# A change to a kernel

A Trainium2 kernel in raw Bass. Each change is traced through the code before it is run; then its result is given, and at the end why.

## The inputs

From the reference program:

~~~python
D_MODEL = 1024
BATCH = 1
SEQ = 256
DEPTH = 1
HEAD_DIM = 64
RWKV_HEADS = 12
RWKV_WIDTH = RWKV_HEADS * HEAD_DIM
DECAY_LORA = 64
ICLR_LORA = 64
GATE_LORA = 128
ATTN_GROUPS = ((128, 1), (512, 4), (2048, 16))
HEADS_PER_GROUP = 4
ATTN_HEADS = HEADS_PER_GROUP * len(ATTN_GROUPS)
ATTN_WIDTH = ATTN_HEADS * HEAD_DIM
ATTN_OUT_WIDTH = HEADS_PER_GROUP * HEAD_DIM
ATTN_BLOCK = 128
ROPE_THETA = 10000.0
D_FF = -(-8 * D_MODEL // (3 * 256)) * 256
SHIFT_WIDTH = 3 * RWKV_WIDTH + DECAY_LORA + ICLR_LORA + GATE_LORA
IN_WIDTH = SHIFT_WIDTH + 3 * ATTN_WIDTH + 2 * D_MODEL
NORM_EPS = 1e-6
GN_EPS = 64e-5
DEPTH_2 = 2
HEAD_DIM_2 = D_MODEL // 16
NSA_HEADS = 8
NSA_KV_GROUPS = 2
FOX_HEADS = 4
MOBA_HEADS = 4
MIX_WIDTH = (NSA_HEADS + FOX_HEADS + MOBA_HEADS) * HEAD_DIM_2
ROPE_DIM = HEAD_DIM_2 // 4
ROPE_THETA_2 = 500000.0
CMP_LEN = 32
CMP_STRIDE = 16
CMP_HIDDEN = 4 * HEAD_DIM_2
SLC_LEN = 64
SLC_TOPN = 8
WIN = 512
MOBA_BLOCK = 256
MOBA_TOPK = 3
QBLOCK = 128
def setup_inputs(seed=0):
    out = dict(first_inputs(seed))
    for name, value in second_inputs(seed + 1).items():
        if name != "x":
            out[name + "_2"] = value
    return out
def setup_inputs(seed=0):
    import zlib
    import numpy as np
    out = dict(_drawn_inputs(seed))
    spreads = {}
    factors = {'g_post_mix': 3.297,
     'w2': 8.0,
     'k_k': 3.583,
     'k_a': 2.856,
     'lnx_w': 4.956,
     'lnx_b': 8.0,
     'g_pre_ffn': 2.757,
     'g_post_ffn': 4.017,
     'norm_g_2': 3.259,
     'b_ada_2': 5.547,
     'fox_fbias_2': 64.0,
     'cmp_pos_2': 6.478}
    for name, (base, spread) in spreads.items():
        noise = np.random.default_rng([zlib.crc32(name.encode()), seed]).standard_normal(out[name].shape)
        drawn = base * np.exp(spread * noise) if base else spread * noise
        out[name] = __import__('jax').numpy.asarray(drawn.astype(out[name].dtype))
    for name, factor in factors.items():
        out[name] = (out[name] * factor).astype(out[name].dtype)
    return out
~~~

## The kernel

This version passes the check below. Parts that the changes do not touch are left out, as marked.

~~~python
import math
from contextlib import ExitStack
import numpy as np
import concourse.bass as bass
from concourse import mybir
F32 = mybir.dt.float32
F32R = mybir.dt.float32r
I32 = mybir.dt.int32
ACT = mybir.ActivationFunctionType
ALU = mybir.AluOpType
AX = mybir.AxisListType
P = 128
D = 1024
S = 256
NT = S // P
KD = D // P
# ... lines 17 to 21 left out
RW = 768
PAIRS = RW // P
# ... lines 24 to 56 left out
def constants():
# ... lines 58 to 65 left out
    row, col = i[:, None], i[None, :]
# ... lines 67 to 99 left out
    ang = (np.arange(S, dtype=np.float32)[None, :] * inv[i % half][:, None]).astype(np.float32)
# ... lines 101 to 176 left out
FIRST = 4
# ... lines 178 to 193 left out
    def settle(self):
        self.engine.wait_ge(self.sem, self.base + self.n)
def wait(engine, sem, value):
    if isinstance(value, int) and value <= 0:
        return
    engine.wait_ge(sem, value)
def build(nc, T, out):
    with ExitStack() as ctx:
        def sb(name, shape, dt=F32):
# ... lines 203 to 208 left out
        xn = sb("xn", [P, NT, D])
# ... lines 210 to 220 left out
        row = sb("row", [P, D])
        mod = sb("mod", [P, 72])
        mod_sums = sb("mod_raw", [P, 3 * 72 + 4])
        mod_raw, mod_raw_layers = mod_sums[:, 0:216].rearrange("p (l n) -> p l n", l=3), mod_sums[:, 72:220]
        mod_scale = sb("mod_scale", [P, 3, KD])
        mod_gate = sb("mod_gate", [P, 3, KD])
        stat = sb("stat", [P, 48])
# ... lines 228 to 234 left out
        c2_row = sb("c2_row", [P, D])
        sums = sb("ada_sums", [P, 2, 4])
        ARENA = 24064
        with nc.sbuf_tensor("split", [P, 18432], F32R) as split:
            pass
        arena = sb("arena", [P, ARENA])
        h_hi, h_lo = (split[:, a:a + 2048].rearrange("p (k n) -> p k n", k=KD) for a in (0, 2048))
# ... lines 242 to 245 left out
        bank = [psum[:, b, :] for b in range(8)]
# ... lines 247 to 254 left out
        def PR(name, a=0, b=None):
            at, w = PARAM_AT[name]
            return params[:, at + a:at + (w if b is None else b)]
# ... lines 258 to 260 left out
        def places(start, *widths):
            out = []
            for w in widths:
                out.append(arena[:, start:start + w])
                start += w
            assert start <= ARENA, start
            return out
        shifted, sgw, iclr, gate1, o1 = places(0, 5120, 1536, 1536, 1536, 512)
# ... lines 269 to 271 left out
        qk1, v1, p1, pt1 = places(Z2, 3072, 1536, 2 * 1152, 1152)
# ... lines 273 to 275 left out
        xy0, xy1, inv_n, inv_w, nw, kt, bt, scores0, scores1, vkb0, avk0, kr0 = places(
# ... lines 277 to 284 left out
        norm_kk = arena[:, Z2 + 4608:Z2 + 6144]
        dev, sq = places(Z2 + 6656, 1536, 1536)
        sig, merged = arena[:, Z2:Z2 + 4096], arena[:, Z2 + 4096:Z2 + 6144]
        ytmp = arena[:, Z2 + 6144:Z2 + 6656].rearrange("p (b n) -> p b n", b=2)
        xn_flat = xn[:].rearrange("p t n -> p (t n)")
        kk = xn_flat[:, 0:1536]
# ... lines 291 to 298 left out
        krs = [[a.rearrange("p (h k n) -> p h k n", h=2, k=2) for a in pair]
               for pair in ((kr0[:, 0:512], kr0[:, 512:1024]), (xn_flat[:, 1536:2048], rot_flat))]
        ada_tile = arena[:, 18304:22400].rearrange("p (b n) -> p b n", b=4)
        c_row = arena[:, 22400:23424]
        ada_head = arena[:, 0:16 * D].rearrange("p (b n) -> p b n", b=16)
        raw_all = raw[:].rearrange("p a n -> p (a n)")
        h1_hi, h1_lo = (split[:, a:a + 2048].rearrange("p (k n) -> p k n", k=KD) for a in (5120, 7168))
# ... lines 306 to 312 stand in the diff
        o2 = arena[:, 12288:14336]
        pb, pt = places(14336, 6 * 384, 4 * 384)
        zb, lf8 = places(18432, 1024, 256)
        v2 = v2.rearrange("p (t n) -> p t n", t=NT)
        zb = zb.rearrange("p (i j g c) -> p i j g c", i=2, j=16, g=2)
# ... lines 318 to 324 left out
        cmp_side = arena[:, 19712:23808]
        ident = K("ident")
        s_params, s_const, s_x, s_lora, s_layers, s_c = (sem(n + "_loaded") for n in ("params", "const", "x", "lora", "layers", "c"))
# ... lines 328 to 332 left out
        apart_full = [sem(f"apart{b}_full") for b in range(4)]
        apart_used = sem("apart_used")
# ... lines 335 to 353 left out
        c_ready = sem("c_ready")
        mod_ready = sem("mod_ready")
# ... lines 356 to 367 left out
        bank_full = sem("bank_full")
        fin_read = sem("fin_read")
        x_ready = sem("x_ready")
        fss_ready = sem("fss_ready")
# ... lines 372 to 426 left out
        pass_done = sem("pass_done")
# ... lines 428 to 508 left out
        def _(sp):
            sp.dma_start(params[:], T["params"]).then_inc(s_params, 16)
            released = [None, None]
            def load(g, src, release):
                if released[0]:
                    wait(sp, *released[0])
                n = src.shape[-1]
                sp.dma_start(ring[:, g % 2, 0:n], src).then_inc(slot_full[g % 2], 16)
                released[:] = [released[1], release]
            def ffn_split(g, f, done=None):
                up, dn = 2 * FC * f, FC * f
                def step(c, i=0):
                    sp.wait_ge(up_low, up + 2 * (c - 1) + 2 * i)
                    sp.dma_start(ring[:, (g + c) % 2], T["up"][FC * f + c + i]).then_inc(slot_full[(g + c) % 2], 16)
                    sp.wait_ge(dn_low, dn + c - 1 + i)
                    sp.dma_start(ring_down[:, c % 2], T["down"][FC * f + c + i]).then_inc(down_full[c % 2], 16)
                    if f < ADA_FFNS:
                        m = ADA_PER_FFN * f + c - 2
                        for q in range(4):
                            sp.wait_ge(apart_used, 32 + 4 * (m - 1) + q + 1 + 4 * i)
                            sp.dma_start(ada_slot[:, q], T["ada"][ADA1_CHUNKS - FIRST + m + i, :, q * D:(q + 1) * D]).then_inc(apart_full[q], 16)
                for c in range(2):
                    load(g + c, T["up"][FC * f + c], (up_low, up + 2 * (c + 1)))
                wait(sp, down_done, FC * f)
                if done is not None:
                    sp.wait_ge(bank_full, done)
                for c in range(2):
                    sp.dma_start(ring_down[:, c], T["down"][FC * f + c]).then_inc(down_full[c], 16)
                with sp.Fori(0, FC - 3, 2) as i:
# ... lines 538 to 541 left out
            sp.dma_start(c_row, T["c"].broadcast_to([P, D])).then_inc(s_c, 16)
            sp.dma_start(x[:], T["x"].rearrange("p (t n) -> p t n", t=NT)).then_inc(s_x, 16)
            for b in range(len(HEAD) - 1):
                sp.dma_start(ada_head[:, HEAD[b]:HEAD[b + 1]].rearrange("p b n -> p (b n)"), T["ada_head"][:, HEAD[b] * D:HEAD[b + 1] * D]).then_inc(head_full[b], 16)
                if b == 4:
                    sp.dma_start(const[:], T["const"]).then_inc(s_const, 16)
            g = G_MIX1
# ... lines 549 to 554 stand in the diff
                    if r >= 0:
                        ada_row(r)
                if c == 1:
                    sp.dma_start(early[:, 0:EARLY_N], T["early"]).then_inc(s_lora, 16)
                    sp.wait_ge(c_ready, 1)
                    sp.dma_start(c2_row[:], T["c_2"].broadcast_to([P, D])).then_inc(s_c, 16)
# ... lines 561 to 578 stand in the diff
                ffn_split(g, 1 + 2 * l)
                g += FC
                for c, part in enumerate(IN2_ORDER):
                    a, w = IN2_AT[part], 8 * IN2_WIDTHS[part]
                    used = (cm_full, 48 + 16 * l + 4 * (part + 1)) if part < 4 else (tm_full, 4 + 4 * l + 2 * (part - 3))
                    load(g + c, T["in2"][l, :, a:a + w], used)
                    if c == 1:
                        sp.wait_ge(down_done, FC * (2 + 2 * l))
                        sp.dma_start(side, T["cmp1"][2 * l + 1]).then_inc(side_loaded, 16)
                        sp.wait_ge(apart_used, 32 + 4 * ADA_PER_FFN * (2 * l + 2))
                        sp.dma_start(cmp_side, T["cmp1"][2 * l]).then_inc(cmp_loaded, 16)
                sp.wait_ge(cmp_full, l + 1)
                sp.dma_start(side, T["w_out2"][2 * l + 1]).then_inc(side_loaded, 16)
                load(g + 6, T["w_out2"][2 * l], (bank_full, DONE_MIX2 + PER_LAYER_DONE * l + 3))
                sp.wait_ge(o_ready, 8 * (l + 1))
                sp.dma_start(now[:], T["layers"][l + 1]).then_inc(s_layers, 16)
                ffn_split(g + MIX2_CHUNKS, 2 + 2 * l, DONE_MIX2 + PER_LAYER_DONE * l + 4)
            sp.wait_ge(s_layers, 16 * (LAYERS + 1))
            for t in range(NT):
                sp.wait_ge(y_ready, t + 1)
                sp.dma_start(out[:, t], xn[:, t]).then_inc(s_out, 16)
            sp.wait_ge(s_out, 16 * NT)
        @block.tensor
        def _(pe):
# ... lines 603 to 606 left out
            def transposes(n, t):
                for q in range(2):
                    pe.wait_ge(xn_ready, 3 * n + 1 + (t and 1 + q))
                    for k in range(4 * q, 4 * q + 4):
                        last = pe.transpose(bank[t if q else 6 + t][:, (k % 4) * P:(k % 4 + 1) * P], xn[:, t, k * P:(k + 1) * P], ident)
                    last.then_inc(ht_full, 1)
            def gate_row(n, column, part=range(KD)):
                if part[0] == 0:
                    wait(pe, fin_read, 4 * n)
                for k in part:
                    last = mm(bank[2 + k // 4][:, (k % 4) * P:(k % 4 + 1) * P], column[:, k:k + 1].broadcast_to([P, P]), ident,
                              start=True, stop=True)
                if part[-1] == KD - 1:
                    last.then_inc(row_full, 1)
            def hand_over(n, column, mods, behind_ffn):
                pe.wait_ge(mod_ready, mods)
# ... lines 623 to 628 left out
                gate_row(n, column, range(6, KD))
# ... lines 630 to 632 left out
            def ffn_split(f, n):
                def up_first():
                    def block(h, terms, last_term=False):
                        for j in range(4):
                            dst = bank[4 + j // 2][:, (j % 2) * S:(j % 2 + 1) * S]
                            for k in range(4):
                                a, kt_ = slice(k * 512 + j * P, k * 512 + j * P + P), 4 * h + k
                                for n, (w, r) in enumerate(terms):
                                    last = mm(dst, w[:, h, a], r[:, kt_], start=(kt_ == 0 and j % 2 == 0 and n == 0 and not last_term and h == 0 and w is up_hi),
                                              stop=(last_term and kt_ == KD - 1), skip_group_check=True)
# ... lines 643 to 697 left out
            def tile(table, base, j, w, dst=None):
                wait(pe, cm_evac, since(base, j - 1))
# ... lines 700 to 704 left out
            def rotate(table, base, rbase, j):
# ... lines 706 to 709 left out
                wait(pe, rope_used, since(rbase, r - 1))
                mm(bank[6 + r % 2][:, 0:S], K(kind), raw[:, q % 3, 1:S + 1], start=True, stop=True).then_inc(rope_full, 1)
            def first_projection():
# ... lines 713 to 716 left out
                for j in range(len(T1)):
                    wait(pe, cm_evac, since(0, j - 1))
# ... lines 719 to 774 left out
            def attention1():
                def heads(i):
                    return [((4 * g + i) // 2, half(i % 2), (4 * g + i) * HD) for g in range(3)]
                def qk(i):
                    wait(pe, s1_max, i)
# ... lines 780 to 790 left out
                for i in range(4):
                    pe.wait_ge(s1_prob, i + 1)
                    wait(pe, s1_tr, 3 * i)
# ... lines 794 to 806 left out
                    wait(pe, s1_o, i)
# ... lines 808 to 811 left out
            def rwkv():
# ... lines 813 to 816 left out
                for w in range(PAIRS):
                    wait(pe, lr_ready, w - 1)
# ... lines 819 to 826 left out
                pe.wait_ge(lr_ready, PAIRS)
                def unit(ps, n):
# ... lines 829 to 832 left out
                    wait(pe, tr_ready, u)
                    if n == 0:
                        wait(pe, av_ready, ps)
# ... lines 836 to 839 left out
                    wait(pe, sc_ready, u)
# ... lines 841 to 861 left out
                def levels(ps):
                    for j in range(len(LEVELS)):
                        q = (ps * len(LEVELS) + j) * 2
                        for lp in range(2):
# ... lines 866 to 869 left out
                            wait(pe, w_ready, q + lp - 1)
# ... lines 871 to 876 left out
                        if j == 0:
                            av(ps)
                            wait(pe, pass_done, ps)
# ... lines 880 to 905 left out
                def tail(ps):
# ... lines 907 to 937 left out
                    for step, z in ((0, 0), (1, 128)):
                        wait(pe, m_ready, 2 * ps + 1 if step else 0)
# ... lines 940 to 964 left out
                pe.wait_ge(pass_done, PAIRS // 2)
# ... lines 966 to 980 left out
            def merge():
                w = chunk(G_GATES + 4)
                pe.wait_ge(cm_evac, CM_G + 16)
                for n in range(16):
                    if n >= 8 and n % 4 == 0:
                        w = chunk(G_GATES + 5 + (n - 8) // 4)
                    if n == 8:
                        pe.wait_ge(gn_ready, PAIRS)
                    wait(pe, ym_read, n - 1)
# ... lines 990 to 996 left out
            def mixer2(l):
# ... lines 998 to 1065 left out
                def qk(p):
                    wait(pe, s_max, behind(U, p - 1))
# ... lines 1068 to 1087 left out
                def turn(p):
                    for e in range(2):
                        u = 2 * p + e
                        pe.wait_ge(p_ready, 2 * U + u + 1)
                        wait(pe, t_ready[e], behind(U, p))
# ... lines 1093 to 1095 left out
                def pv(p):
# ... lines 1097 to 1100 left out
                    if first:
                        wait(pe, o_ready, behind(8 * l, pair - 1))
# ... lines 1103 to 1161 left out
        def _(act):
# ... lines 1163 to 1166 left out
            def high_up(f, g, c, h, i=0):
                if h == 0:
                    act.wait_ge(slot_full[(g + c) % 2], full_count(g + c, i))
                wait(act, half_done, 2 * FC * f + 2 * (c - 1) + h + 1 + 2 * i if c else 0)
# ... lines 1171 to 1178 left out
            def ffn_split(f, g, following=None):
                def one(c, i=0):
# ... lines 1181 to 1186 left out
                    wait(act, act_ready, FC * f + c + i - 1 if c >= 2 else FC * f)
                    F(silu[:, c % 2], bank[4 + 2 * (c % 2)], ACT.Silu).then_inc(silu_ready, 1)
# ... lines 1189 to 1197 left out
            def norm(n, sub, mods=None, rows=True, split_of=None):
                f(stat[:, 30:31], K("ones", 0, 1) if n else PR("mu", 0, 1), ACT.Sqrt)
                for t in range(NT):
                    for j in (2 * t, 2 * t + 1):
# ... lines 1202 to 1206 left out
                        f(xn[:, t, c], x[:, t, c], ACT.Square, accum_out=stat[:, 20 + j:21 + j]).then_inc(ss_ready, 1)
                    act.wait_ge(ss_ready, 4 * n + 2 * t + 2)
                    act.wait_ge(ms_ready, 2 * n + t + 1)
                    f(stat[:, 4 + t:5 + t], stat[:, 21 + 2 * t:22 + 2 * t], ACT.Sqrt, bias=stat[:, 2 + t:3 + t], scale=1.0 / D).then_inc(sd_ready, 1)
# ... lines 1211 to 1213 left out
                act.wait_ge(mod_ready, mods)
                def modulated(dst, t):
                    for k in range(4):
                        last = f(dst[:, k, t * P:(t + 1) * P], bank[6 + t][:, k * P:(k + 1) * P], ACT.Identity,
                                 bias=mod[:, 24 * sub + k:24 * sub + k + 1], scale=mod_scale[:, sub, k:k + 1])
# ... lines 1219 to 1229 left out
            def high_piece(j):
# ... lines 1231 to 1237 left out
                f(piece[j % 3][0], ring[:, (G_MIX1 + c) % 2, n * D:(n + 1) * D], ACT.Copy).then_inc(w_high, 1)
            def channel_major(table, base, qbase, part=range(64)):
                for j, (kind, q, _, dest) in enumerate(table):
# ... lines 1241 to 1243 left out
                    if q is not None:
                        wait(act, cm_out, since(qbase, q - 2))
# ... lines 1246 to 1252 left out
            def rms_of_output(n, done, downs=None):
                f(stat[:, 31:32], K("ones", 0, 1), ACT.Sqrt)
                for t in range(NT):
                    for j in (2 * t, 2 * t + 1):
                        if j == 3 and downs is not None:
# ... lines 1258 to 1264 stand in the diff
            def early_gate(j):
                act.wait_ge(cm_full, CM_G + j + 1)
                f(gate_raw[j], bank[3 if j == 1 else 0][:, 0:S], ACT.Copy).then_inc(cm_evac, 1)
            def attention1():
                def exps(i):
                    act.wait_ge(s1_max, i + 1)
                    c = 2 * (i % 2)
                    for q, (a, b) in enumerate(((0, P), (P, 384))):
                        last = f(p1[:, i % 2, :, a:b], p1[:, i % 2, :, a:b], ACT.Exp, bias=nb[:, c + q:c + q + 1], scale=SCALE,
                                 accum_out=rs[:, c + q:c + q + 1])
# ... lines 1275 to 1287 left out
            def rwkv():
# ... lines 1289 to 1292 left out
                def low_rank(w):
# ... lines 1294 to 1296 left out
                    f(sgw[:, c], b0[:, 0:S], ACT.Sigmoid, bias=PR("w0", w, w + 1))
                    f(iclr[:, c], b1[:, 0:S], ACT.Sigmoid, bias=PR("a0", w, w + 1))
# ... lines 1299 to 1317 left out
                for w in range(2, PAIRS):
# ... lines 1319 to 1325 left out
                for ps in range(PAIRS // 2):
                    beside = ps < PAIRS // 2 - 1
                    for j in range(len(LEVELS)):
                        for lp in range(2):
                            q = (ps * len(LEVELS) + j) * 2 + lp
                            act.wait_ge(w_full, q + 1)
                            wait(act, p_full, q - 1)
# ... lines 1333 to 1349 left out
                    f(ymix[:, ps * 512:(ps + 1) * 512].rearrange("p (w r n) -> p r w n", r=2, n=C),
                      psum[:, 2:4, 0:S].rearrange("p r (w n) -> p r w n", n=C), ACT.Copy).then_inc(pass_done, 1)
# ... lines 1352 to 1356 left out
            def mixer2(l):
# ... lines 1358 to 1374 left out
                def exps(i):
                    act.wait_ge(s_max, U + i + 1)
                    c = 4 * (i % 3)
                    for e in range(2):
                        for q, (a, b) in enumerate(((0, P), (P, 384))):
                            part = pb[:, (2 * i + e) % 6, a:b]
                            last = f(part, part, ACT.Exp, bias=nb[:, c + 2 * e + q:c + 2 * e + q + 1], scale=SCALE, accum_out=rs[:, c + 2 * e + q:c + 2 * e + q + 1])
# ... lines 1382 to 1390 left out
                for i in range(2, NP + 4):
                    if i < NP:
                        exps(i)
                    if 2 <= i < NP + 2:
                        p = i - 2
                        act.wait_ge(t_full, 2 * (U + p) + 2)
                        wait(act, pv_full, behind(U, p - 1))
# ... lines 1398 to 1402 left out
            act.wait_ge(s_c, 16)
            f(c_row, c_row, ACT.Silu).then_inc(c_ready, 1)
# ... lines 1405 to 1417 left out
                f(v1[:, i % 2, a:b], bank[i][:, 0:b - a], ACT.Copy).then_inc(tm_ready, 1)
            act.wait_ge(s_c, 32)
            f(c2_row[:], c2_row[:], ACT.Silu).then_inc(c_ready, 1)
            attention1()
# ... lines 1422 to 1427 stand in the diff
            f(cos2[:], cos2[:], ACT.Sin).then_inc(trig_ready, 1)
            act.wait_ge(ym_full, 16)
            high_up(0, G_FFN1, 0, 0)
            rms_of_output(0, DONE_MIX1)
# ... lines 1432 to 1446 left out
        def _(dve):
            v = Steps(dve, dve_step)
            tt, ts, stt = dve.tensor_tensor, dve.tensor_scalar, dve.scalar_tensor_tensor
            mod3 = mod[:].rearrange("p (s j k) -> p s j k", s=3, j=3)
            def angles():
# ... lines 1452 to 1456 left out
                m = turns
                v(dve.tensor_copy(posf, pos_i))
                v.settle()
                v(ts(ang, posf, K("inv_freq2"), None, ALU.mult))
                v.settle()
                for dst, quarter in ((sin2, 0.0), (cos2, 0.25)):
                    v(ts(m, ang, 1 / (2 * math.pi), quarter, ALU.mult, ALU.add))
# ... lines 1464 to 1468 left out
                    v(stt(posf, m, -turn_hi, ang, ALU.mult, ALU.add))
                    v.settle()
                    v(stt(posf, m, -turn_lo, posf, ALU.mult, ALU.add))
                    v.settle()
                    v(ts(posf, posf, quarter * 2 * math.pi, None, ALU.add))
                    v.settle()
                    last = ts(dst[:], posf, math.pi, -math.pi, ALU.min, ALU.max)
# ... lines 1476 to 1478 left out
            def dot(weights, c_of, out):
                return dve.tensor_tensor_reduce(out=weights, in0=weights, in1=c_of, scale=1.0, scalar=0.0, op0=ALU.mult, op1=ALU.add, accum_out=out)
            def ada_first(j):
                if j in HEAD:
                    dve.wait_ge(head_full[HEAD.index(j)], 16)
                last = dot(ada_head[:, j], c_row, mod_raw[:, 0, j:j + 1])
                if j % 4 == 3:
                    last.then_inc(ada_used, 1)
# ... lines 1487 to 1492 stand in the diff
                    dve.wait_ge(apart_full[q], 128 + 16 * (m + 1) + 16 * i)
                    dot(ada_slot[:, q], c2_row[:], sums[:, c % 2, q:q + 1]).then_inc(apart_used, 1)
                dve.wait_ge(apart_used, 32 + 4 * (m + 1) + 4 * i)
                dve.tensor_copy(mod_raw_layers[:, bass.ds(4 * m + 4 * i, 4)], sums[:, c % 2]).then_inc(sums_kept, 1)
# ... lines 1497 to 1533 left out
            def mean_square(n, t):
                dve.wait_ge(ss_ready, 4 * n + 2 * t + 1)
                ts(stat[:, 2 + t:3 + t], stat[:, 20 + 2 * t:21 + 2 * t], 1.0 / D, EPS, ALU.mult, ALU.add).then_inc(ms_ready, 1)
            def normed(n, t):
                dve.wait_ge(sd_ready, 2 * n + t + 1)
                v(dve.reciprocal(stat[:, 6 + t:7 + t], stat[:, 4 + t:5 + t]))
                v.settle()
                for c in ((slice(0, 512), slice(512, D)) if t else (slice(0, D),)):
                    ts(xn[:, t, c], x[:, t, c], stat[:, 6 + t:7 + t], None, ALU.mult).then_inc(xn_ready, 1)
            def modulate(n, sub, split):
                def modulated(dst, t):
                    for k in range(4, 8):
                        last = ts(dst[:, k, t * P:(t + 1) * P], bank[t][:, (k - 4) * P:(k - 3) * P], mod_scale[:, sub, k:k + 1],
                                  mod[:, 24 * sub + k:24 * sub + k + 1], ALU.mult, ALU.add)
# ... lines 1548 to 1577 left out
            def output_rms(n, t):
                dve.wait_ge(fss_ready, 4 * n + 2 * t + 1)
                ts(stat[:, 12 + t:13 + t], stat[:, 8 + 2 * t:9 + 2 * t], 1.0 / D, EPS, ALU.mult, ALU.add).then_inc(fms_ready, 1)
# ... lines 1581 to 1603 left out
            def low_piece(j):
# ... lines 1605 to 1607 left out
                tt(lo, ring[:, (G_MIX1 + c) % 2, n * D:(n + 1) * D], hi.bitcast(F32), ALU.subtract).then_inc(w_low, 1)
            def kk_norms(j):
                if j == KK_SCALED:
                    dve.wait_ge(cm_out, 12)
                    for w in range(PAIRS):
                        last = ts(kk[:, w * S:(w + 1) * S], k_t[:, w * S:(w + 1) * S], PR("k_k", w, w + 1), None, ALU.mult)
# ... lines 1614 to 1621 left out
            def channel_major(table, base, qbase, rbase, part=range(64)):
                for j, (kind, q, r, dest) in enumerate(table):
# ... lines 1624 to 1627 left out
                    if kind == "shift":
                        dve.wait_ge(cm_pre, q + 1)
                        stt(dest, pre[:, q % 3], PR("mu", j, j + 1), raw[:, q % 3, 1:S + 1], ALU.mult, ALU.add).then_inc(cm_out, 1)
# ... lines 1631 to 1639 left out
                    if table is T1:
                        if j % 2:
                            ada_beside(j // 2)
                        kk_norms(j)
            def masked_max(dst, scores, mask, out):
                return dve.tensor_tensor_reduce(out=dst, in0=scores, in1=mask, scale=1.0, scalar=-3e38, op0=ALU.add, op1=ALU.max, accum_out=out)
            def attention1():
                def maxima(i):
                    dve.wait_ge(s1_full, i + 1)
                    wait(dve, s1_t, 3 * (i - 1))
# ... lines 1650 to 1653 left out
                                         mx[:, c + 3 * q + g:c + 3 * q + g + 1]))
                    v.settle()
                    v(dve.tensor_reduce(mx[:, c + 6:c + 8], mx[:, c:c + 6].rearrange("p (q g) -> p q g", q=2), AX.X, ALU.max))
                    v.settle()
                    ts(nb[:, 2 * (i % 2):2 * (i % 2) + 2], mx[:, c + 6:c + 8], -SCALE, None, ALU.mult).then_inc(s1_max, 1)
# ... lines 1659 to 1671 stand in the diff
                        dve.tensor_copy(pt1[:, g], bank[(7, 2, 1)[g]][:, 0:384]).then_inc(s1_tr, 1)
            def rwkv():
                col = lambda a, w: a[:, w * S:(w + 1) * S]
                by_chunk = lambda a: a.rearrange("p (c n) -> p c n", c=4)
                def scans(ps, lp):
# ... lines 1677 to 1682 left out
                def keys(ps, lp):
                    w = 2 * ps + lp
                    v(ts(kbuf[:, lp], col(iclr, w), PR("k_a", w, w + 1), PR("k_a", w, w + 1), ALU.mult, ALU.subtract))
                    v.settle()
                    v(stt(kbuf[:, lp], kbuf[:, lp], 1.0, col(k_t, w), ALU.add, ALU.mult))
# ... lines 1688 to 1694 left out
                def products(ps, lp):
                    w, decay = 2 * ps + lp, decays[ps % 2]
                    v(stt(cs[:, lp], col(r_t, w), PR("r_k", w, w + 1), kbuf[:, lp], ALU.mult, ALU.mult))
                    v.settle()
                    tt(by_chunk(kbuf[:, lp]), by_chunk(kt[:, lp]), decay[:, lp, :, C:C + 1].broadcast_to([P, 4, C]), ALU.mult).then_inc(dve_prep, 1)
                def masked(ps, n):
# ... lines 1701 to 1703 left out
                    v(tt(scores[:, pair].rearrange("p e k n -> p e (k n)"), psum[:, 4:6, 0:5 * C], K("score_mask").unsqueeze(1).broadcast_to([P, 2, 5 * C]),
# ... lines 1705 to 1708 left out
                    tt(xys[ps % 2][:, lp, 0, 2 * h:2 * h + 2], scores[:, pair, 4], K("ident_stack").unsqueeze(1).broadcast_to([P, 2, C]),
# ... lines 1710 to 1723 left out
                for ps in range(PAIRS // 2):
                    beside = ps < PAIRS // 2 - 1
# ... lines 1726 to 1753 left out
                    for step, b, t in ((0, bank[1], 128), (1, bank[0], 256)):
                        for lp in range(2):
                            last = stt(trans[:, lp, step], K("ident_stack"), decay[:, lp, step + 1, C:C + 1], b[:, t + lp * HD:t + (lp + 1) * HD],
# ... lines 1757 to 1766 left out
                    last.then_inc(g_ready, 1)
                dve.wait_ge(gn_sums, 1)
                stt(dev, psum[:, 0:3].rearrange("p b n -> p (b n)"), -1.0 / HD, ymix, ALU.mult, ALU.add).then_inc(gn_dve, 1)
                dve.wait_ge(gn_sums, 2)
# ... lines 1771 to 1776 stand in the diff
                    v.settle()
                    v(tt(col(dev, w), col(dev, w), col(r_t, w), ALU.add))
                    v.settle()
                    tt(col(ymix, w), col(dev, w), col(gate1, w), ALU.mult).then_inc(gn_ready, 1)
            def merge():
                dve.wait_ge(cm_evac, CM_G + 16)
                for n in range(16):
                    dve.wait_ge(ym_full, n + 1)
                    if n < 8:
                        tt(merged[:, n * S:(n + 1) * S], bank[4 + n % 2][:, 0:S], sig[:, (8 + n) * S:(9 + n) * S], ALU.mult).then_inc(ym_read, 1)
                    else:
# ... lines 1788 to 1793 stand in the diff
                v(tt(mod[:, 0:24], mod_raw[:, l + 1, 0:24], NOW("b_ada", 0, 24), ALU.add))
                v.settle()
                v(stt(mod_scale[:, 0], mod3[:, 0, 1], 1.0, NOW("norm_g", 0, KD), ALU.add, ALU.mult))
                ts(mod_gate[:, 0], mod3[:, 0, 2], 0.5, None, ALU.mult).then_inc(mod_ready, 1)
                dve.wait_ge(mod_ready, 3 + 2 * l)
            def mod_rest(l):
                dve.wait_ge(sums_kept, ADA_PER_FFN * (2 * l + 2))
                v(tt(mod[:, 24:72], mod_raw[:, l + 1, 24:72], NOW("b_ada", 24, 72), ALU.add))
                v.settle()
                v(stt(mod_scale[:, 1:3], mod3[:, 1:3, 1], 1.0, NOW("norm_g", KD, 3 * KD).rearrange("p (s k) -> p s k", s=2), ALU.add, ALU.mult))
                v(ts(mod_gate[:, 2], mod3[:, 2, 2], 0.5, None, ALU.mult))
                dve.tensor_copy(mod_gate[:, 1], mod3[:, 1, 2]).then_inc(mod_ready, 1)
                dve.wait_ge(mod_ready, 4 + 2 * l)
            def mixer2(l):
# ... lines 1808 to 1812 left out
                for i in range(2):
                    for par in range(2):
                        h = half(par)
                        for g in range(2):
                            z = cm2[h, i * S:(i + 1) * S] if g == par else bank[i][h, 0:S]
                            pos = NOW("cmp_pos", 16 * i, 16 * i + 16)[h]
                            for jh in range(2):
                                zz = z.rearrange("p (r j q) -> p j r q", j=8, q=2)[:, :, jh:jh + 15, par]
                                last = tt(zb[h, i, 8 * jh:8 * jh + 8, g, 0:15], zz, pos[:, 8 * jh:8 * jh + 8].unsqueeze(2).broadcast_to([HD, 8, 15]), ALU.add)
# ... lines 1822 to 1826 left out
                v(tt(xf, v2[:, :, 792:796], NOW("fox_bias").unsqueeze(1).broadcast_to([P, 2, 4]), ALU.add))
# ... lines 1828 to 1838 left out
                for rep in range(2):
                    last = stt(lf8[:, :, 64 * rep:64 * rep + 4], ftmp[:, 24:32].rearrange("p (t n) -> p t n", t=2), -1 / SCALE,
# ... lines 1841 to 1846 left out
                for h in range(2):
                    last = dve.tensor_copy(ghrep[:, h].rearrange("p (g r c) -> p g r c", g=2, r=4),
                                           bank[3][:, P + 64 + 32 * h:P + 96 + 32 * h].rearrange("p (g c) -> p g c", g=2).unsqueeze(2).broadcast_to([P, 2, 4, 16]))
# ... lines 1850 to 1855 left out
                tt(vblk, bank[3][:, 64:128].unsqueeze(1).broadcast_to([P, 8, HD]), K("cmp_block").unsqueeze(2).broadcast_to([P, 8, HD]),
# ... lines 1857 to 1863 left out
                for e in range(2):
                    v(tt(csm4[:, :, 4 * e:4 * e + 4], bank[e][:, 0:128].rearrange("p (t h c) -> p t h c", t=2, h=4),
                         K("cmp_add").rearrange("p (t c) -> p t c", t=2).unsqueeze(2).broadcast_to([P, 2, 4, 16]), ALU.add))
# ... lines 1867 to 1870 left out
                tt(csm3, csm3, cst[:, 0:16].unsqueeze(2).broadcast_to([P, 16, 16]), ALU.subtract).then_inc(cs_sub, 1)
                dve.wait_ge(cs_exp, l + 1)
                v(tt(csm4, csm4, K("cmp_keep").rearrange("p (t c) -> p t c", t=2).unsqueeze(2).broadcast_to([P, 2, 8, 16]), ALU.mult))
# ... lines 1874 to 1882 left out
                tt(csm3, csm3, cst[:, 48:64].unsqueeze(2).broadcast_to([P, 16, 16]), ALU.mult).then_inc(cs_prob, 1)
                def maxima(i):
                    dve.wait_ge(s_full, U + i + 1)
                    wait(dve, t_full, 2 * behind(U, i - 2))
# ... lines 1887 to 1911 left out
                for i in range(2, NP + 2):
# ... lines 1913 to 1918 left out
                    wait(dve, pv_full, behind(U, p - 1))
                    dve.tensor_copy(pt[:, (2 * p) % 4], bank[T_BANK[0]][:, 0:384]).then_inc(t_ready[0], 1)
            dve.wait_ge(c_ready, 1)
# ... lines 1922 to 1924 left out
            for j in range(4 * FIRST):
                ada_first(j)
            dve.wait_ge(s_params, 16)
            dve.wait_ge(ada_used, FIRST)
            v(tt(mod[:, 0:16], mod_raw[:, 0, 0:16], PR("b_ada1", 0, 16), ALU.add))
            v.settle()
            stt(mod_scale[:, 0], mod3[:, 0, 1], 1.0, PR("g_norm", 0, KD), ALU.add, ALU.mult).then_inc(mod_ready, 1)
            dve.wait_ge(mod_ready, 1)
            modulate(0, 0, False)
            dve.wait_ge(w_high, 1)
            tt(h1_lo, hT[:], h1_hi.bitcast(F32), ALU.subtract).then_inc(w_low, 1)
            low_piece(2)
# ... lines 1937 to 1954 stand in the diff
            ffn_split(0, G_FFN1, 1, lambda: mod_first(0), G_LAYER)
            hand_over(1, DONE_FFN1, True, 0, True, FC)
            for l in range(LAYERS):
                G_A = G_LAYER + PER_LAYER * l
# ... lines 1959 to 1971 left out
            for t in range(NT):
                dve.wait_ge(sd_ready, 16 + t + 1)
                v(dve.reciprocal(stat[:, 6 + t:7 + t], stat[:, 4 + t:5 + t]))
                v.settle()
                stt(xn[:, t], x[:, t], stat[:, 6 + t:7 + t], row[:], ALU.mult, ALU.mult).then_inc(y_ready, 1)
        @block.gpsimd
        def _(pool):
            g = Steps(pool, pool_step)
            tt, ts = pool.tensor_tensor, pool.tensor_scalar
            def channel_major(table, base, qbase, part=range(64)):
                for j, (kind, q, _, _) in enumerate(table):
# ... lines 1983 to 1985 left out
                    wait(pool, cm_out, since(qbase, q - 2))
# ... lines 1987 to 2010 left out
            def rwkv():
# ... lines 2012 to 2027 left out
                def carried(ps, lp):
                    decay = decays[ps % 2]
                    g.settle()
                    tt(by_chunk(bbuf[:, lp]), by_chunk(bt[:, lp]), decay[:, lp, :, C:C + 1].broadcast_to([P, 4, C]), ALU.mult).then_inc(pool_prep, 1)
# ... lines 2032 to 2037 left out
                def next_n(ps, j, lp):
                    n, four = ps * len(LEVELS) + j, slice(4 * lp, 4 * lp + 4)
                    wait(pool, w_full, 2 * n + lp - 3)
# ... lines 2041 to 2106 left out
def program(nc, arrays):
    T = {n: nc.dram_tensor(f"in_{n}", a.shape, mybir.dt.from_np(a.dtype), kind="ExternalInput").ap() for n, a in arrays.items()}
# ... lines 2109 to 2118 left out
~~~

## The check

Each version is built for the chip and then run in the instruction-level simulator with its race detector on. The run must end, and the outputs must be finite and agree with the reference within bounds. A version can fail by a data race, a semaphore race, a deadlock, NaN or inf, wrong values, a read of memory that it has not written, or a refusal by the build. The simulator fills memory that was never written with NaN and refuses most reads of bytes that still belong to an earlier tile. The race detector takes semaphore waits and drains, with what follows from them, as order. Queue order serves between TensorE's matmuls and transposes, except in the row-tile case below; on another engine it does not order a compute instruction's write after an earlier compute instruction's read, whatever the distance. It also counts as data races, when nothing orders them, two engines on one PSUM bank and 32-partition quadrant, reads included; two matmuls from different row tiles of one tiling mode into one bank and quadrant; and two Pool instructions in which different Q7 cores both read or both write the same 16 partitions, the cores being counted from each operand's start partition. A wait on an engine's compute instruction covers its earlier compute instructions. Most reads of SBUF or PSUM bytes last written under another tensor's name are refused, padding included.

## Change 1, to the kernel above

~~~diff
--- before.py
+++ after.py
@@ -306,7 +306,8 @@
         piece = [(scratch_split[:, 0:1024], scratch_split[:, 1024:2048]), (scratch_split[:, 2048:3072], row_split[:]), (split[:, 9216:10240], split[:, 16384:17408])]
         gate_raw = [row[:, j * S:(j + 1) * S] for j in range(4)] + [cos2[:], sin2[:], raw_all[:, 512:512 + S], scratch[:, 2568:2568 + S]]
         ada_slot = arena[:, 19712:23808].rearrange("p (b n) -> p b n", b=4)
-        posf, ang, turns, pos_i = places(20000, S, S, S, S)
+        posf, ang, turns, pos_i, late0, late1, c_late = places(19968, S, S, S, S, D, D, D)
+        late_tile = [late0, late1, xn[:, 0], xn[:, 1]]
         pos_i = pos_i.bitcast(I32)
         (cm2, v2, gh, ghrep, kcmp, vblk, csm, cpt, f_pos, f_neg, g2sig, ftmp, cst, gt) = places(
             0, 4096, 1592, 64, 256, 16, 512, 256, 256, 256, 256, 48, 48, 64, P)
@@ -549,6 +550,9 @@
             def ada_row(r):
                 wait(sp, apart_used, r - 3)
                 sp.dma_start(ada_tile[:, r % 4], T["ada"][r // 4, :, (r % 4) * D:(r % 4 + 1) * D]).then_inc(apart_full[r % 4], 16)
+            def late_row(r):
+                wait(sp, apart_used, r - 3)
+                sp.dma_start(late_tile[r % 4], T["ada"][r // 4, :, (r % 4) * D:(r % 4 + 1) * D]).then_inc(apart_full[r % 4], 16)
             for c in range(9):
                 load(g + c, T["in1"][c], (w_low, 4 * c + 3) if c else (cm_full, 4))
                 for r in range(2 * c - 2, 2 * c):
@@ -561,18 +565,25 @@
             load(g + 9, T["in1_v"], (w_low, 37))
             g = G_GATES
             for c in range(4):
-                for r in ((16, 17, 18, 19), (20, 21, 22, 23), range(24, 32), ())[c]:
-                    ada_row(r)
                 load(g + c, T["gates1"][c], (cm_full, 32 + 4 * (c + 1)))
+            sp.wait_ge(pass_done, PAIRS // 2)
+            sp.dma_start(c_late, T["c"].broadcast_to([P, D])).then_inc(s_c, 16)
+            for r in range(16, 20):
+                late_row(r)
             sp.wait_ge(gn_sums, 2)
             sp.dma_start(pos_i, T["pos"].broadcast_to([P, S])).then_inc(s_lora, 16)
             sp.dma_start(now[:], T["layers"][0]).then_inc(s_layers, 16)
             load(g + 4, T["w_b"], (ym_full, 8))
-            sp.wait_ge(pass_done, PAIRS // 2)
             sp.dma_start(side, T["w_out"][1]).then_inc(side_loaded, 16)
+            for r in (20, 21):
+                late_row(r)
             for c in range(2):
                 load(g + 5 + c, T["w_a"][c], (ym_full, 8 + 4 * (c + 1)))
+            for r in range(22, 26):
+                late_row(r)
             load(g + 7, T["w_out"][0], (bank_full, 3))
+            for r in range(26, 32):
+                late_row(r)
             ffn_split(G_FFN1, 0, DONE_MIX1 + 4)
             for l in range(LAYERS):
                 g = G_LAYER + PER_LAYER * l
@@ -1258,7 +1269,8 @@
                             act.wait_ge(down_done, downs)
                         else:
                             act.wait_ge(bank_full, done + j + 1)
-                        f(xn_flat[:, j * 512:(j + 1) * 512], bank[j], ACT.Square, accum_out=stat[:, 8 + j:9 + j]).then_inc(fss_ready, 1)
+                        squares = xn_flat if n else arena[:, 10240:12288]
+                        f(squares[:, j * 512:(j + 1) * 512], bank[j], ACT.Square, accum_out=stat[:, 8 + j:9 + j]).then_inc(fss_ready, 1)
                     act.wait_ge(fss_ready, 4 * n + 2 * t + 2)
                     act.wait_ge(fms_ready, 2 * n + t + 1)
                     f(stat[:, 14 + t:15 + t], stat[:, 9 + 2 * t:10 + 2 * t], ACT.Sqrt, bias=stat[:, 12 + t:13 + t], scale=1.0 / D).then_inc(fsd_ready, 1)
@@ -1422,6 +1434,8 @@
             rwkv()
             act.wait_ge(cm_evac, CM_G + 9)
             to_row(0)
+            act.wait_ge(s_c, 48)
+            f(c_late, c_late, ACT.Silu).then_inc(c_ready, 1)
             channel_major(TG, CM_G, 0, range(9, 16))
             act.wait_ge(ang_ready, 1)
             f(sin2[:], sin2[:], ACT.Sin)
@@ -1487,6 +1501,9 @@
             def ada_beside(j):
                 dve.wait_ge(apart_full[j % 4], 16 * (j // 4 + 1))
                 dot(ada_tile[:, j % 4], c_row, mod_raw[:, 0, 4 * FIRST + j:4 * FIRST + j + 1]).then_inc(apart_used, 1)
+            def ada_late(r):
+                dve.wait_ge(apart_full[r % 4], 16 * (r // 4 + 1))
+                dot(late_tile[r % 4], c_late, mod_raw[:, 0, 4 * FIRST + r:4 * FIRST + r + 1]).then_inc(apart_used, 1)
             def ada_layers(f, c, i=0):
                 m = ADA_PER_FFN * f + c - 1
                 for q in range(4):
@@ -1659,13 +1676,11 @@
                 dve.wait_ge(kk_ready, 1)
                 maxima(0)
                 for i in range(4):
-                    ada_beside(24 + 2 * i)
                     dve.wait_ge(s1_exp, i + 1)
                     c = 2 * (i % 2)
                     dve.reciprocal(ri[:, c:c + 2], rs[:, c:c + 2]).then_inc(s1_scale, 1)
                     if i < 3:
                         maxima(i + 1)
-                    ada_beside(25 + 2 * i)
                     wait(dve, s1_pv, i)
                     for g in range(3):
                         dve.wait_ge(s1_t, 3 * i + g + 1)
@@ -1771,6 +1786,9 @@
                 ts(sq, psum[:, 5:8].rearrange("p b n -> p (b n)"), 1.0 / HD, GN_EPS, ALU.mult, ALU.add).then_inc(gn_dve, 1)
                 dve.wait_ge(gn_sd, 1)
                 dve.reciprocal(sq, sq).then_inc(gn_dve, 1)
+                dve.wait_ge(c_ready, 3)
+                for r in range(16, 19):
+                    ada_late(r)
                 dve.wait_ge(gn_pool, 2)
                 for w in range(PAIRS):
                     v(ts(col(dev, w), col(dev, w), PR("lnx_w", w, w + 1), PR("lnx_b", w, w + 1), ALU.mult, ALU.add))
@@ -1788,6 +1806,7 @@
                         j = n - 8
                         wait(dve, ym_ready, j - 1)
                         tt(ytmp[:, n % 2], bank[4 + n % 2][:, 0:S], sig[:, j * S:(j + 1) * S], ALU.mult).then_inc(ym_read, 1)
+                        ada_late(19 + j)
             def mod_first(l):
                 dve.wait_ge(sums_kept, ADA_PER_FFN * (2 * l + 1))
                 dve.wait_ge(s_layers, 16 * (l + 1))
@@ -1937,18 +1956,21 @@
             channel_major(T1, 0, 0, 0)
             for j in range(35, 38):
                 low_piece(j)
-                ada_beside(j - 19)
-            for j in range(19, 24):
-                ada_beside(j)
+            dve.wait_ge(apart_used, 16)
+            v(tt(mod[:, 16:24], mod_raw[:, 0, 16:24], PR("b_ada1", 16, 24), ALU.add))
+            v.settle()
+            v(tt(mod_gate[:, 0], mod3[:, 0, 2], PR("g_post", 0, KD), ALU.mult))
             attention1()
-            dve.wait_ge(apart_used, 4 * 8)
-            v(tt(mod[:, 16:48], mod_raw[:, 0, 16:48], PR("b_ada1", 16, 48), ALU.add))
-            v.settle()
-            v(stt(mod_scale[:, 1], mod3[:, 1, 1], 1.0, PR("g_norm", KD, 2 * KD), ALU.add, ALU.mult))
-            tt(mod_gate[:, 0:2], mod3[:, 0:2, 2], PR("g_post").rearrange("p (s k) -> p s k", s=2), ALU.mult).then_inc(mod_ready, 1)
             rwkv()
             angles()
             merge()
+            for r in range(27, 32):
+                ada_late(r)
+            dve.wait_ge(apart_used, 4 * 8)
+            v(tt(mod[:, 24:48], mod_raw[:, 0, 24:48], PR("b_ada1", 24, 48), ALU.add))
+            v.settle()
+            v(stt(mod_scale[:, 1], mod3[:, 1, 1], 1.0, PR("g_norm", KD, 2 * KD), ALU.add, ALU.mult))
+            tt(mod_gate[:, 1], mod3[:, 1, 2], PR("g_post", KD, 2 * KD), ALU.mult).then_inc(mod_ready, 1)
             low_up(0, G_FFN1, 0, 0)
             hand_over(0, DONE_MIX1, True, 1, True)
             dve.wait_ge(c_ready, 2)
~~~

### Trace

1. Hunks in order.
- Arena names: `posf, ang, turns, pos_i` move from 20000 to 19968. `late0`, `late1`, `c_late` are new, and `late_tile` also takes `xn[:, 0]`, `xn[:, 1]`.
- SP: `late_row` is added. Rows 16 to 31 leave the gate loads and come after `pass_done`, with a third load on `s_c`. The `pass_done` wait moves earlier.
- ACT: `rms_of_output(0)` puts its squares in arena 10240:12288. A third Silu increments `c_ready`.
- DVE: `ada_late` is added. The `ada_beside` calls leave `attention1` and its front. Rows 16-18 go into `rwkv`, 19-26 into `merge`, 27-31 after it. The second `mod` block is split, with `mod_ready` now after `merge`.

2. Space. 19968 + 4*256 = 20992. `late0` is 20992:22016, `late1` 22016:23040, `c_late` 23040:24064. The end equals `ARENA = 24064`, so `assert start <= ARENA` holds. The bitcast of `pos_i` keeps 256 words.

3. What sits below 19968? The line that sets `Z2` is left out. `qk1..pt1` take 3072+1536+2304+1152 = 8064 words from `Z2`, and `ada_tile`, live beside them, starts at 18304, which fits `Z2` = 10240. Then `sig` is 10240:14336, `merged` 14336:16384, `ytmp` up to 16896, `dev` 16896:18432, `sq` 18432:19968. `posf` begins exactly after `sq`, so the load of `pos_i` and the late tiles miss all of these.

4. Rows 0 to 15. SP's `range(2 * c - 2, 2 * c)` ends at c=8 with rows 14, 15. DVE formerly took 16, 17, 18 at `ada_beside(j - 19)`, so 0..15 come before. `dve.wait_ge(apart_used, 16)` is thus met without a late row. It covers `mod_raw` 16:24 (rows 0-7), which is what the new `mod[:, 16:24]` reads. `v.settle()` stands before `mod_gate[:, 0]` reads `mod3[:, 0, 2]`, which is columns 16:24.

5. Does `c_late` close a cycle? SP waits `pass_done` 3, loads, and `s_c` reaches 48. ACT increments `pass_done` inside `rwkv()`, before its wait for 48. The gate loads g+2, g+3 stand before SP's new wait, and nothing that SP issues after it is needed for a pass. ACT then waits for cm_evac CM_G+9 and runs `to_row(0)`. DVE waits `c_ready` 3 after its last `gn_dve` increment, so ACT's `gn_sd` work is not held by it.

6. Can the `s_c` waits be met by another increment? ACT passes `s_c` 32 before `attention1()`, and the third load is issued only after ACT's later `pass_done`. `c_ready` is incremented by ACT alone, and later waits for 2 are already satisfied. No semaphore race.

7. Late slots by hand. Row 16: SP waits `apart_used` 13. Row 19: 16. All have been reached. DVE takes 16, waiting `apart_full[0]` at 16*5 = 80, then 17, 18. Row 20 waits 17 (row 16 read), row 21 waits 18. Row 22 waits 19. Row 23 waits 20, given by row 19 at merge n=8. Row 25 waits 22, given by row 21 at n=10. Row 26 comes after `load(g + 7)`, whose slot release is `ym_full` 12. DVE needs row 26 only at n=15. Row 31 waits 28. Full counts end at 128, where `ada_layers` starts its own.

8. Deadlock in merge? PE at n=8 needs chunk g+5, loaded after cm_full 48. At n=12 it needs g+6, loaded after `ym_full` 8. Both are issued before row 22. Row 23 needs DVE at n=8, which needs `ym_full` 9, which needs g+5 and `gn_ready`. `gn_ready` needs rows 16-18, issued before the `gn_sums` wait. At n=10 DVE multiplies first, incrementing `ym_read`, and then takes row 21, so PE reaches 12. The chain moves.

9. Bytes under the late tiles. Arena 20992 onward and `xn_flat` (`kk` in 0:1536, `krs` in 1536:2048) are pass scratch. SP writes there only after `pass_done` 3, which ACT gives after the last pass's PE output, so a wait on it covers the earlier PE reads. Other aliases of `xn_flat` may be in lines 291-298, left out; where `ymix` lives is not printed, so this rests open.

10. Squares. DVE can still read rows 30, 31 in `xn` while ACT runs `rms_of_output(0)`, hence the new target, which is `sig` 0..7. Those are read by DVE at n=8..15. ACT writes after `bank_full` DONE_MIX1+1, whose matmuls contract over all merged columns, produced after those multiplies. For n=1 and up the target remains `xn_flat`. `norm(1)` squares into `xn` only after a residual update that needs DVE's product in `hand_over`, which follows row 31 on DVE.

11. `ada_slot` overlaps the late tiles and `c_late`. At m=0, SP waits 29, 30, 31, 32 for q=0..3. q=1 is 20736:21760 and touches `late0`, last used by row 28 and done at 29. q=2 is 21760:22784 and touches `late0` and `late1`, row 29 being done at 30. q=3 is 22784:23808 and touches `c_late`, needed until row 31, done at 32. Each wait suffices, and `up_low` stands in front too.

12. Does a wait for `mod_ready` 2 now hang? `to_row(0)` on ACT needs PE's first `gate_row`, before gate tiles 9-15, while DVE's increment now follows `merge`, which waits for cm_evac CM_G+16. If PE waited for 2 before that first `gate_row`, a cycle would form. The printed `gate_row` waits only `fin_read`; the printed `mod_ready` waits of PE and ACT are in `hand_over` and `norm`, which for this sub-layer come after the merge. The call for n=0 is left out. `mod_gate[:, 0]` is written before `attention1`, and later DVE increments that PE waits on in `rwkv` (`dve_prep`, `sc_ready`) cover it, since a wait covers earlier instructions of the engine.

13. The late `mod` block: `dve.wait_ge(apart_used, 4 * 8)` covers rows 8-31, which are `mod_raw` 24:48. `settle` precedes the readers. ACT's earlier reads of `mod` use columns below 16. `mod_gate[:, 1]` takes `PR("g_post", KD, 2 * KD)`, the second half as before. Values are the same.

14. Weighing. No printed line fails. The riskiest new access is the DMA of row 18 into `xn[:, 0]` over `kk`, closed by `sp.wait_ge(pass_done, PAIRS // 2)`. The residual risks are an unseen PE wait on `mod_ready` 2, which would hang, and an unseen alias in `xn`. The forecast is a pass.

Verdict before the run: it passes the check (chance of passing: 72 in 100).

### Result

The version passed the check. It also gave the right result on a Trainium2 chip.

## Why change 1 passed

A near version failed with a data race:

~~~text
RaceCondition: Single-core race (core 0)
WRITE(xn) without proper synchronization with prior op WRITE(xn) which is DVE instruction #469, but this WRITE is only synchronized with DVE instructions through #464.
Prior Instruction I-10683 : DVE TENSOR_TENSOR_REDUCE wait:S[apart2_full]>=128 out=[dt.float32@xn_set:[[2048, 128], [1, 1024]], dt.float32@mod_raw_set+46:[[220, 128], [1, 1]]] in=[dt.float32@xn_set:[[2048, 128], [1, 1024]], dt.float32@arena_set+23040:[[24064, 128], [1, 1024]], 0, 1] isa_opcode=174 verify=True op_name=TENSOR_TENSOR_REDUCE rd1_en=True subdim=0 shape=CustomDveShape.TTSS imm2=0.0 row=1 perf_max=0 stateful=False 
[cut]
~~~

From that version to this one:

~~~diff
--- before.py
+++ after.py
@@ -1270,5 +1270,6 @@
                         else:
                             act.wait_ge(bank_full, done + j + 1)
-                        f(xn_flat[:, j * 512:(j + 1) * 512], bank[j], ACT.Square, accum_out=stat[:, 8 + j:9 + j]).then_inc(fss_ready, 1)
+                        squares = xn_flat if n else arena[:, 10240:12288]
+                        f(squares[:, j * 512:(j + 1) * 512], bank[j], ACT.Square, accum_out=stat[:, 8 + j:9 + j]).then_inc(fss_ready, 1)
                     act.wait_ge(fss_ready, 4 * n + 2 * t + 2)
                     act.wait_ge(fms_ready, 2 * n + t + 1)
~~~

The moved reductions reuse `xn` as landing tiles: `late_tile = [late0, late1, xn[:, 0], xn[:, 1]]`. `dot` is called with `out=weights`, so each late row also writes its tile. Rows 30 and 31 now run after `merge()`. `rms_of_output(0)` on ACT starts once `bank_full` is reached, and that orders it behind the merge products, not behind `ada_late(30)` or `ada_late(31)`.

The near version kept `xn_flat` as the target of ACT's Square. Its message names the earlier write: a DVE TENSOR_TENSOR_REDUCE on `xn` with wait `apart2_full`>=128 and accumulator `mod_raw` column 46. That is row 30, since 16 + 30 = 46 and 16*(30//4 + 1) = 128. The message cuts off the later write. It must be a Square at n=0 into `xn[:, 0]` (j=0 or 1): the difference moves nothing but the target of the four n=0 Squares, and the race is gone.

In this version `squares = xn_flat if n else arena[:, 10240:12288]` sends the n=0 squares to the arena. Those words are the first half of `sig`, which DVE reads in the multiplies of the `n >= 8` branch, the last of them at n=15. So the `bank_full` wait can cover them; the PE lines of that chain are left out. The deciding rule comes from the check and the message: two engines' writes to the same bytes need a semaphore order.

The trace in hindsight. The forecast was right. Step 10 decided it: it asked about rows 30 and 31 in `xn` against `rms_of_output(0)`, and the near run confirms that danger for row 30. It spoke only of DVE reads; the race reported is write against write, because `dot` writes its tile too. Recounted: row 23's wait of 20, the `ym_full` 12 release before row 26, and 29 to 32 for `ada_slot` at m=0. Steps 3, 5, 9, 10 and 12 rest partly on left-out lines. The result settles step 12's doubt about PE and `mod_ready`, and for the simulator step 9's doubt about aliases in `xn`. Left unchecked was that `c_late` also overlaps the old `c_row` at 23040:23424.

To carry over. When deferred work borrows a buffer as its landing tile, list every later writer of that buffer on other engines and find the wait that covers the last deferred instruction, counting an in-place reduction's `out` as a write.
